# A change to a kernel

A Trainium2 kernel in Tile. Each change is traced through the code before it is run; then its result is given, and at the end why.

## The inputs

From the reference program:

~~~python
D_MODEL = 1024
BATCH = 1
SEQ = 256
DEPTH = 2
GRID_W = 64
CTX_LEN = 256
EPS = 1e-6
ROPE_BASE = 10000.0
MLA_HEADS = 8
MLA_NOPE = 64
MLA_ROPE = 32
MLA_V = 64
MLA_Q_RANK = 256
MLA_KV_RANK = 128
Q_BLOCK = 128
RET_HEADS = 4
RET_DK = 64
RET_DV = 128
RET_CHUNK = 128
GLA_HEADS = 4
GLA_DK = 64
GLA_DV = 128
GLA_GATE_RANK = 16
GLA_TAU = 16.0
GLA_CHUNK = 64
N_BRANCH = 3
BRANCH_W = 512
D_FF = 2816
N_EXPERTS = 8
TOP_K = 2
N_DENSE = (DEPTH + 1) // 2
N_MOE = DEPTH // 2
IN_SPLITS = (
    MLA_Q_RANK, MLA_KV_RANK, MLA_ROPE,
    RET_HEADS * RET_DK, RET_HEADS * RET_DK, RET_HEADS * RET_DV, RET_HEADS * RET_DV,
    GLA_HEADS * GLA_DK, GLA_HEADS * GLA_DK, GLA_HEADS * GLA_DV, GLA_HEADS * GLA_DV,
    2 * GLA_GATE_RANK,
    N_BRANCH * D_MODEL,
)
IN_TOTAL = sum(IN_SPLITS)
kernel_name = 'hybrid_mla_retnet_gla_moe_prefix_dit'
~~~

The reference program's inputs, by name, type and shape:

~~~text
x: float32 [1, 256, 1024]
c: float32 [1, 1024]
ctx: float32 [1, 256, 1024]
c_ctx: float32 [1024]
mod_w: float32 [2, 1024, 6144]
mod_b: float32 [2, 6144]
norm1_w: float32 [2, 1024]
norm2_w: float32 [2, 1024]
w_in: float32 [2, 1024, 6592]
mla_q_norm: float32 [2, 256]
mla_w_uq: float32 [2, 256, 768]
mla_kv_norm: float32 [2, 128]
mla_w_ukv: float32 [2, 128, 1024]
ret_decay_logit: float32 [2, 2, 4]
ret_norm_w: float32 [2, 512]
gla_w_gate: float32 [2, 2, 16, 256]
gla_b_gate: float32 [2, 2, 256]
gla_norm_w: float32 [2, 512]
w_branch: float32 [2, 3, 512, 1024]
w_out: float32 [2, 1024, 1024]
ffn_w_gate: float32 [1, 1024, 2816]
ffn_w_up: float32 [1, 1024, 2816]
ffn_w_down: float32 [1, 2816, 1024]
moe_router: float32 [1, 1024, 8]
moe_w_gate: float32 [1, 8, 1024, 2816]
moe_w_up: float32 [1, 8, 1024, 2816]
moe_w_down: float32 [1, 8, 2816, 1024]
final_norm_w: float32 [1024]
~~~

## The kernel

This version passes the check below. Parts that the changes do not touch are left out, as marked.

~~~python
from contextlib import ExitStack
import numpy as np
import concourse.bass as bass
import concourse.tile as tile
from concourse import mybir
F32 = mybir.dt.float32
F32R = mybir.dt.float32r
I32 = mybir.dt.int32
AF = mybir.ActivationFunctionType
OP = mybir.AluOpType
AX = mybir.AxisListType.X
D = 1024
KT = D // 128
CTX = 256
NT = 4
EPS = 1e-6
GRID_W = 64
IN_TOTAL = 6592
C_CQ, C_RQ, C_RK, C_RV, C_RG, C_GQ, C_GK, C_GV, C_GR, C_GZ, C_BG = (
    0, 416, 672, 928, 1440, 1952, 2208, 2464, 2976, 3488, 3520)
FF = 2816
NFT = FF // 128
NE = 8
MLA_SCALE = 96.0 ** -0.5
S1 = ((3, 2, 2), 5, 9)
S2 = ((15, 3, 2), 7, 3)
BIG = 4
AHEAD = 2
PACE = 1.9, 1.9, 1.9
# ... lines 30 to 33 left out
    def put(name, a):
        a = np.asarray(a, f).reshape(128, -1)
        off[name] = (sum(c.shape[1] for c in cols), a.shape[1])
        cols.append(a)
    put("ident", np.eye(128))
    def angles(pos, half):
        inv = (f(10000.0) ** (-np.arange(half, dtype=f) / f(half))).astype(f)
        ang = pos.astype(f)[:, None] * inv[None, :]
        return np.cos(ang).astype(f), np.sin(ang).astype(f)
# ... lines 43 to 46 left out
        cc, sc = angles(pos % GRID_W, 8)
# ... lines 48 to 61 left out
    same = (s_ // 64) == blk
    def rng(lo, hi):
        return ((s_ > lo) & (s_ <= hi)).astype(f)
# ... lines 65 to 67 left out
    def rng2(lo, hi):
        return ((s_ >= lo) & (s_ < hi)).astype(f)
# ... lines 70 to 86 left out
CST, COFF = _constants()
class Kern:
    def __init__(s, tc, A, out, dbg=None):
        s.tc, s.nc, s.A, s.out, s.dbg = tc, tc.nc, A, out, dbg or {}
        s.n = 0
        s.sz = {}
        s.usage = False
        s.nw, s.every = 0, 0
    def t(s, pool, shape, dt=F32, tag=None, bufs=None):
        s.n += 1
        b4 = int(np.prod(shape[1:])) * 4
        o = s.sz.get(tag, (0, 0))
        s.sz[tag] = (max(b4, o[0]), max(bufs or 1, o[1]))
        kw = {} if bufs is None else {"bufs": bufs}
        return pool.tile(list(shape), dt, name=f"{tag}_{s.n}", tag=tag, **kw)
    def ps(s, tag):
        return s.t(s.pp, [128, 512], F32, tag, s.psb[tag])
    def dump(s, name, ap):
        if name in s.dbg:
            s.nc.sync.dma_start(s.dbg[name], ap)
    def cst(s, name, shape=None):
        return s.cm[name]
    def consts(s, pool, names):
        o0 = COFF[names[0]][0]
        o1 = sum(COFF[names[-1]])
        c = s.t(pool, [128, o1 - o0], F32, "c_" + names[0], 1)
        s.nc.gpsimd.dma_start(c, s.A["cst"][:, o0:o1])
        for n in names:
            o, w = COFF[n]
            s.cm[n] = c[:, o - o0:o - o0 + w]
    def region(s, name):
        return s.tc.tile_pool(name=f"{name}{s.n}", bufs=1, reuse_waits="tile")
    def load(s, out, in_):
        s.last = s.nc.sync.dma_start(out, in_).ins
    def copy(s, eng, out, in_):
        if eng == "a":
            s.nc.scalar.copy(out, in_)
        else:
            s.nc.vector.tensor_copy(out, in_)
    def split(s, hi, lo, src):
        s.nc.scalar.copy(hi, src)
        s.nc.vector.tensor_tensor(lo, src, hi.bitcast(F32), OP.subtract)
# ... lines 129 to 148 left out
    def mm3(s, ps, l, r, first, last):
        m = s.nc.tensor.matmul
        m(ps, l[0], r[0], start=first, stop=False)
        m(ps, l[0], r[1], start=False, stop=False)
        m(ps, l[1], r[0], start=False, stop=last)
    def mmw(s, ps, items, first, last, wleft):
        m = s.nc.tensor.matmul
        ops = []
        for l, r in items:
            ops.append((l[0], r[0]))
            ops.append((l[0], r[1]) if wleft else (l[1], r[0]))
        for l, r in items:
            ops.append((l[1], r[0]) if wleft else (l[0], r[1]))
        for i, (l, r) in enumerate(ops):
            m(ps, l, r, start=first and i == 0, stop=last and i == len(ops) - 1)
    def rsqrt(s, out, v, n):
        s.nc.vector.tensor_scalar(v, v, EPS, None, OP.add)
        s.nc.gpsimd.tensor_tensor(out, v, s.mhalf[:, :n], OP.pow)
    def small(s, n, tag="sm"):
        return s.t(s.cp, [128, n], F32, f"{tag}{n}", 6)
    def start(s):
        nc, A = s.nc, s.A
# ... lines 171 to 176 left out
        s.vcol = cp.tile([128, 128], F32, name="vcol")
        s.vectors(nc.scalar, ("c", "c_ctx"))
        th = cp.tile([128, 16], F32, name="th")
        nc.scalar.activation(th, s.vcol[:, 0:16], AF.Tanh, scale=0.5)
        nc.vector.scalar_tensor_tensor(th, th, 1.0, s.vcol[:, 0:16], OP.add, OP.mult)
        s.cond = cp.tile([128, KT, 2], F32, name="cond")
# ... lines 183 to 186 left out
        s.mhalf = cp.tile([128, 8], F32, name="mhalf")
        nc.gpsimd.memset(s.mhalf, -0.5)
        s.ones32 = cp.tile([128, 32], F32, name="ones32")
# ... lines 190 to 206 left out
        ps = s.ps("tr")
        nc.tensor.transpose(ps[:, :n], rows[:n], s.ident[:n, :n])
        nc.vector.tensor_copy(s.vcol[:, r0:r0 + n], ps[:, :n])
    def head_norms(s):
        s.vectors(s.nc.gpsimd, ("mla_q_norm", "mla_kv_norm", "ret_norm_w", "gla_norm_w"))
        s.hn = s.cp.tile([128, 16], F32, name="hn")
        r0 = s.vrow["ret_norm_w"][0]
        s.nc.vector.tensor_scalar(s.hn, s.vcol[:, r0:r0 + 16], 0.5, None, OP.mult)
    def vc(s, name, l, per):
        r = s.vrow[name][0] + l * per
        return s.vcol[:, r:r + per]
    def mod_start(s):
        nc = s.nc
        rows = s.t(s.sb, [96, 128], F32, "t2", s.nt2)
        nc.scalar.dma_start(rows, s.A["mod_b"].rearrange("l (r p) -> (l r) p", p=128))
        ps = s.ps("tr")
        nc.tensor.transpose(ps[:, :96], rows, s.ident[:96, :96])
        s.bcol = s.cp.tile([128, 2, 48], F32, name="bcol")
        nc.vector.tensor_copy(s.bcol, ps[:, :96].rearrange("p (l r) -> p l r", l=2))
        s.modc = [s.cp.tile([128, 48, 2], F32, name=f"modc{l}") for l in range(2)]
        nc.gpsimd.memset(s.modc[1], 0.0)
        s.mdone, s.mchain, s.mrun = (0, 0), s.mod_chain(), True
    def mod_load(s, raw, l, c, n):
        s.load(raw, s.A["mod_w"][l].rearrange("(k p) c -> p k c", p=128)[:, :, c * 128:(c + n) * 128])
        return l, c, n, raw
    def mod_mm(s, l, c, n, raw):
        nc = s.nc
        ps = s.ps("mm")
        w = n * 128
        for k in range(KT):
            j = 32 * (k % 4)
            nc.tensor.matmul(ps[j:j + 32, :w], s.cond32[:, k, :], raw[:, k, :], start=(k < 4), stop=(k >= 4))
        part = s.t(s.sb, [128, 512], F32, "t2", s.nt2)
        nc.scalar.copy(part[:, :w], ps[:, :w])
        return l, c, n, part
    def mod_fin(s, l, c, n, part):
        nc = s.nc
        pt = s.ps("mm")
        for b in range(n):
            nc.tensor.matmul(pt[:, 2 * b:2 * b + 2], part[:, b * 128:(b + 1) * 128], s.cst("sel2"),
                             start=True, stop=True)
        nc.vector.tensor_tensor(s.modc[l][:, c:c + n, :], pt[:, :2 * n].rearrange("p (b s) -> p b s", b=n),
                                s.bcol[:, l, c:c + n].unsqueeze(2).to_broadcast([128, n, 2]), OP.add)
    def mod_chain(s):
        nc = s.nc
        def load(l, c, q):
            raw = s.t(s.sb, [128, 2, 512], F32, "mraw", 1)
            s.load(raw, s.A["mod_w"][l].rearrange("(k p) c -> p k c", p=128)[:, 2 * q:2 * q + 2, c * 128:c * 128 + 512])
            return raw
        def sums(acc, raw, q, m):
            for j in range(2):
                k = 2 * q + j
                for st in range(m):
                    f = s.cond[:, k, st:st + 1]
                    if k == 0:
                        nc.scalar.mul(acc[:, st], raw[:, j], f)
                    else:
                        nc.vector.scalar_tensor_tensor(acc[:, st], raw[:, j], f, acc[:, st], OP.mult, OP.add)
        def rows(acc, m):
            ps = s.ps("mm")
            w = m * 128
            for b in range(4):
                nc.tensor.matmul(ps[32 * b:32 * b + 32, :w], s.ones32, acc[:, :, b * 128:(b + 1) * 128],
                                 start=True, stop=True)
            part = s.t(s.sb, [128, 512], F32, "t2", s.nt2)
            nc.scalar.copy(part[:, :w], ps[:, :w])
            return part
        def cols(l, c, part, m):
            pt = s.ps("mm")
            for st in range(m):
                nc.tensor.transpose(pt[:, st * 128:(st + 1) * 128], part[:, st * 128:(st + 1) * 128], s.ident)
            nc.vector.tensor_tensor(s.modc[l][:, c:c + 4, :m],
                                    pt[:, :m * 128].rearrange("p (s b r) -> p b s r", s=m, r=32)[:, :, :, 0],
                                    s.bcol[:, l, c:c + 4].unsqueeze(2).to_broadcast([128, 4, m]), OP.add)
            s.mdone = (l, c + 4)
        todo = [(l, c) for l in range(2) for c in range(0, 48, 4) if (l, c) >= (0, 16)]
        raw = load(*todo[0], 0)
# ... lines 284 to 304 left out
    def tick(s):
        s.nw += 1
        if s.every and s.nw // s.every > (s.nw - 1) // s.every:
            s.trickle()
    def trickle(s):
        if s.mrun and next(s.mchain, "end") == "end":
            s.mrun = False
    def mod_until(s, l, c):
        while s.mdone < (l, c):
            next(s.mchain)
    def mod_scale(s, l, part, w, out=None, k0=0, k1=KT):
        out = s.t(s.cp, [128, KT, 2], F32, "cola", 2) if out is None else out
        n = k1 - k0
        s.nc.vector.scalar_tensor_tensor(out[:, k0:k1], s.modc[l][:, part * 8 + k0:part * 8 + k1], 1.0,
                                         w[:, k0:k1].unsqueeze(2).to_broadcast([128, n, 2]), OP.add, OP.mult)
        return out
    def mod_shift(s, l, part):
        return s.modc[l][:, part * 8:part * 8 + 8]
    def mod_rows(s, l, part, k, f=1.0, pool=None):
        nc = s.nc
        g = s.t(pool or s.rg, [128, 1024], F32, f"grow{k}", 1)
        for j in range(2):
            ps = s.ps("sc")
            for b in range(4):
                i = part * 8 + j * 4 + b
                nc.tensor.matmul(ps[:, b * 128:(b + 1) * 128], s.modc[l][:, i, k:k + 1].to_broadcast([128, 128]),
                                 s.ident, start=True, stop=True)
            nc.scalar.mul(g[:, j * 512:(j + 1) * 512], ps, f)
        return g
    def norm_xn(s, x, out):
        nc = s.nc
        v, r = s.small(1), s.small(1)
        nc.scalar.activation(out, x, AF.Square, scale=1.0 / 32.0, accum_out=v)
        s.rsqrt(r, v, 1)
        nc.vector.tensor_scalar(out, x, r, None, OP.mult)
        return r
    def norm_u(s, xn, tiles, a, b):
        u = s.u_tiles()
        for st in (1, 0):
            if (0 if st else 2) in tiles:
                for k in range(0, KT, 2):
                    s.u_part(u, xn, a, b, st, k)
        return u
    def u_tiles(s):
        return s.t(s.sb, [128, KT, 512], F32R, "uh", 1), s.t(s.sb, [128, KT, 512], F32R, "ul", 1)
# ... lines 350 to 353 left out
        ps = s.ps("tr")
# ... lines 355 to 367 left out
    def nat(s, chunks, n, act, tiles, evac, tag="mm"):
        kk = sum(c[3] for c in chunks)
        for t in tiles:
            ps = s.ps(tag)
            i = 0
            sl = slice(t * 128, (t + 1) * 128)
            for hi, lo, k0, nk in chunks:
                s.mmw(ps[:, :n], [((act[0][:, k0 + k, sl], act[1][:, k0 + k, sl]), (hi[:, k, :n], lo[:, k, :n]))
                                  for k in range(nk)], i == 0, i + nk == kk, False)
                i += nk
            evac(t, ps)
            s.tick()
    def tra(s, chunks, m0, M, act, c0, c1, ps=None):
        ps = s.ps("mm") if ps is None else ps
        kk = sum(c[3] for c in chunks)
        i = 0
        for hi, lo, k0, nk in chunks:
            s.mmw(ps[:M, c0:c1], [((hi[:, k, m0:m0 + M], lo[:, k, m0:m0 + M]),
                                   (act[0][:, k0 + k, c0:c1], act[1][:, k0 + k, c0:c1])) for k in range(nk)],
                  i == 0, i + nk == kk, True)
            i += nk
        s.tick()
        return ps
    def wcols(s, w, c0, n, scale=None, raws=None):
        K = w.shape[0] // 128
        v = w.rearrange("(k p) c -> p k c", p=128)
        step = min(K, max(1, 2048 // n))
        out = []
        for k0 in range(0, K, step):
            nk = min(step, K - k0)
            hi, lo = s.weight(v[:, k0:k0 + nk, c0:c0 + n], None if scale is None else scale[:, k0:k0 + nk], raws)
            out.append((hi, lo, k0, nk))
        return out
# ... lines 401 to 414 left out
    def s8(s, dt=F32, shape=(128, 4, 512)):
        return s.t(s.sb, shape, dt, "s8", s.ns8)
    def mla_in(s, l, u, TQ):
        nc, A = s.nc, s.A
# ... lines 419 to 450 left out
    def mla_up(s, l, TQ):
        nc, A = s.nc, s.A
# ... lines 453 to 457 left out
        cq = (s.cqh, s.cql)
        for t in range(NT):
            sl = slice(t * 128, (t + 1) * 128)
            if t in TQ:
# ... lines 462 to 472 left out
                if t >= 2:
                    s.rope(qn[:, :, 64:96], 8, 32, 8, s.cst("mcos")[:, (t - 2) * 32:(t - 1) * 32],
                           s.cst("msin")[:, (t - 2) * 32:(t - 1) * 32])
                for g in range(2):
                    pt = s.ps("tr")
# ... lines 478 to 487 left out
            s.copy("v", kn[:, :, 0:64], ps.rearrange("p (h d) -> p h d", d=64))
            nc.gpsimd.tensor_copy(kn[:, :, 64:96], s.kr[t].to_broadcast([128, 8, 32]))
            ps = s.ps("mm")
            s.mm3(ps, cs, (hv[:, :, 64:128], lv[:, :, 64:128]), True, True)
# ... lines 492 to 498 left out
    def mla_attn(s, qT, kT, vv, need_ctx):
# ... lines 500 to 504 left out
        for hp in range(4):
            po = s.ps("sc")
            for hh in range(2):
                h = hp * 2 + hh
                q, k = qT[h // 4][:, h % 4], kT[h // 4][:, h % 4]
                for q0, nk in streams:
# ... lines 511 to 513 left out
                        ps = s.ps("sc")
# ... lines 515 to 529 left out
                    for j in range(nk):
                        nc.tensor.matmul(po[hh * 64:hh * 64 + 64, q0 * 128:q0 * 128 + 256],
                                         vv[:, j, h * 64:(h + 1) * 64], pT[:, j, :],
                                         start=(j == 0), stop=(j == nk - 1))
            s.split(yh[:, hp, c0:], yl[:, hp, c0:], po[:, c0:])
        return yh, yl
    def silu_gate(s, l, c, o, u, TQ):
        nc = s.nc
        def evac(t, ps):
            th = s.t(s.sb, [128, 512], F32, "th", 4)
            nc.scalar.activation(th, ps, AF.Tanh, scale=0.5)
            nc.vector.scalar_tensor_tensor(th, th, 1.0, ps, OP.add, OP.mult)
            nc.vector.tensor_tensor(o[:, t], o[:, t], th, OP.mult)
        s.nat(s.wcols(s.A["w_in"][l], c, 512), 512, u, TQ, evac)
    def ret_in(s, l, u, TQ):
        nc, A = s.nc, s.A
        qkT = s.s8()
        def evac(t, ps):
            lo = 0 if t in TQ else 256
            x = s.t(s.sb, [128, 512], F32, "t2", s.nt2)
            s.copy("a", x[:, lo:], ps[:, lo:])
            if t >= 2:
                s.rope(x.rearrange("p (h d) -> p h d", d=64), 8, 64, 32,
                       s.cst("rcos")[:, (t - 2) * 64:(t - 1) * 64], s.cst("rsin")[:, (t - 2) * 64:(t - 1) * 64])
            pt = s.ps("tr")
            b0 = lo // 128
            for b in range(b0, 4):
                nc.tensor.transpose(pt[:, b * 128:(b + 1) * 128], x[:, b * 128:(b + 1) * 128], s.ident)
            s.copy("v", qkT[:, b0:, t * 128:(t + 1) * 128], pt[:, lo:].rearrange("p (b q) -> p b q", q=128))
        ch = s.wcols(A["w_in"][l], C_RQ, 512)
        for t in range(NT):
            lo = 0 if t in TQ else 256
            ps = s.ps("mm")
# ... lines 563 to 572 left out
    def ret_decay(s):
        nc = s.nc
        x = s.cp.tile([128, 16], F32, name="rdl")
        src = s.A["ret_decay_logit"].rearrange("l d h -> (l d h)").unsqueeze(0).to_broadcast([128, 16])
        nc.gpsimd.dma_start(x, src)
        e = s.cp.tile([128, 16], F32, name="rde")
        nc.scalar.activation(e, x, AF.Abs)
        nc.scalar.activation(e, e, AF.Exp, scale=-1.0)
        nc.scalar.activation(e, e, AF.Ln, bias=1.0)
        s.lg = s.cp.tile([128, 16], F32, name="rlg")
        nc.vector.scalar_tensor_tensor(s.lg, x, 0.0, e, OP.min, OP.subtract)
        s.lgn = s.cp.tile([128, 16], F32, name="rlgn")
        nc.vector.tensor_scalar(s.lgn, s.lg, -1.0, None, OP.mult)
        s.lg256 = s.cp.tile([128, 16], F32, name="rl256")
        nc.vector.tensor_scalar(s.lg256, s.lg, 256.0, None, OP.mult)
    def ret_head_D(s, l, h):
        nc = s.nc
        f, b = l * 8 + h, l * 8 + 4 + h
        d = s.cst("dist")
        D0 = s.t(s.rg, [128, 512], F32, "D", 3)
        D1 = s.t(s.rg, [128, 512], F32, "D", 3)
        tmp = s.t(s.sb, [128, 512], F32, "t2", s.nt2)
        nc.vector.tensor_scalar(tmp, d, 0.0, s.lg[:, f:f + 1], OP.max, OP.mult)
        nc.vector.tensor_scalar(D0, d, 0.0, s.lgn[:, b:b + 1], OP.min, OP.mult)
        nc.vector.tensor_tensor(D0, D0, tmp, OP.add)
        nc.scalar.activation(D0, D0, AF.Exp)
        nc.vector.scalar_tensor_tensor(D0, d, 0.0, D0, OP.is_equal, OP.add)
        t2 = s.t(s.sb, [128, 512], F32, "t2", s.nt2)
        nc.scalar.activation(D1, d, AF.Exp, bias=s.lg256[:, f:f + 1], scale=s.lg[:, f:f + 1])
        nc.scalar.activation(t2, d, AF.Exp, bias=s.lg256[:, b:b + 1], scale=s.lgn[:, b:b + 1])
        nc.gpsimd.tensor_tensor(D1, D1, t2, OP.add)
        return D0, D1
    def ret_core(s, l, qkT, rv, out, need_ctx):
        nc = s.nc
        T0 = 0 if need_ctx else 2
        for h in range(4):
# ... lines 609 to 615 left out
                ps = s.ps("sc")
# ... lines 617 to 621 left out
            O = s.ps("sc")
            for t in range(T0, NT):
                srcs = [(0, 0), (1, 1)] if t < 2 else [(2, 0), (3, 1), (4, 2), (5, 3)]
                q0 = (t % 2) * 128
                for i, (a, kt) in enumerate(srcs):
                    nc.tensor.matmul(O[:, t * 128:(t + 1) * 128], Am[:, a, q0:q0 + 128],
                                     rv[:, kt, h * 128:(h + 1) * 128], start=(i == 0), stop=(i == len(srcs) - 1))
            n = NT - T0
            st, mv, r = s.t(s.sb, [128, 4, 6], F32, "bst", 2), s.t(s.sb, [128, 4, 2], F32, "bmv", 2), s.small(4)
            for t in range(T0, NT):
                nc.vector.bn_stats(st[:, t], O[:, t * 128:(t + 1) * 128])
                nc.vector.bn_aggr(mv[:, t], st[:, t])
            var = s.small(4)
            nc.vector.tensor_scalar(var[:, T0:], mv[:, T0:, 1], EPS, None, OP.add)
            nc.gpsimd.tensor_tensor(r[:, T0:], var[:, T0:], s.mhalf[:, :n], OP.pow)
            for t in range(T0, NT):
                sl = slice(t * 128, (t + 1) * 128)
                nc.vector.tensor_scalar(out[:, t, h * 128:(h + 1) * 128], O[:, sl], mv[:, t, 0:1], r[:, t:t + 1],
                                        OP.subtract, OP.mult)
    def yT(s, y, tiles):
        nc = s.nc
        yh = s.s8(F32R)
        yl = s.s8(F32R)
        for t in tiles:
            pt = s.ps("tr")
            for b in range(4):
                nc.tensor.transpose(pt[:, b * 128:(b + 1) * 128], y[:, t, b * 128:(b + 1) * 128], s.ident)
            sl = slice(t * 128, (t + 1) * 128)
            s.split(yh[:, :, sl], yl[:, :, sl], pt.rearrange("p (b q) -> p b q", q=128))
        return yh, yl
    def gla_in(s, l, u, TQ):
        nc, A = s.nc, s.A
        c0 = TQ[0] * 128
        gzw = s.s8(F32, (33, 2, 512))
        gz, wg = gzw[:, 0], gzw[:, 1]
        nc.gpsimd.memset(gz[32:33], 1.0)
        nc.gpsimd.memset(wg, 0.0)
        for d in range(2):
            nc.gpsimd.dma_start(wg[16 * d:16 * d + 16, 256 * d:256 * d + 256], A["gla_w_gate"][l, d])
        nc.gpsimd.dma_start(wg[32:33, :], A["gla_b_gate"][l].rearrange("d c -> (d c)").unsqueeze(0))
        ps = s.tra(s.wcols(A["w_in"][l], C_GZ, 32), 0, 32, u, 0, 512)
        s.copy("a", gz[0:32], ps[0:32])
        la, e = s.s8(), s.s8()
        for t in range(NT):
            ps = s.ps("mm")
            nc.tensor.matmul(ps, gz[:, t * 128:(t + 1) * 128], wg, start=True, stop=True)
            nc.scalar.activation(e[:, t], ps, AF.Abs)
            nc.vector.tensor_scalar(la[:, t], ps, 0.0, None, OP.min)
        nc.scalar.activation(e, e, AF.Exp, scale=-1.0)
        nc.scalar.activation(e, e, AF.Ln, bias=1.0)
        nc.vector.tensor_tensor(la, la, e, OP.subtract)
        gqk = s.s8()
        ch = s.wcols(A["w_in"][l], C_GQ, 512)
        for m in range(4):
            a = c0 if m < 2 else 0
            ps = s.tra(ch, m * 128, 128, u, a, 512)
            if m < 2:
                nc.scalar.mul(gqk[:, m, a:], ps[:, a:], 0.125)
            else:
                s.copy("a", gqk[:, m, a:], ps[:, a:])
        gv = s.s8()
        s.nat(s.wcols(A["w_in"][l], C_GV, 512), 512, u, range(NT), lambda t, ps: s.copy("a", gv[:, t], ps))
        return la, gqk, gv
    def gla_states(s):
        S = []
        for d in range(2):
            S.append([])
            for p in range(2):
                S[d].append([])
                for v in range(2):
                    x = s.t(s.rg, [128, 256], F32, f"S{d}{p}{v}", 1)
                    s.nc.gpsimd.memset(x, 0.0)
                    S[d][p].append(x)
        return S
    def gla_core(s, la, gqk, gv, out, need_ctx):
        nc = s.nc
        S = s.gla_states()
        order = {0: [0, 1, 2, 3], 1: [1, 0, 3, 2]}
        ver = [0, 0]
        seen = [0, 0]
        pre = {}
        def prep(t, d, q_on):
            r = []
            buf = s.s8(F32, (128, 2, 5, 128))
            for p in range(2):
                pa = s.ps("sc")
                w = 512 if q_on else 256
                nc.tensor.matmul(pa[:, :w], la[:, t, d * 256 + p * 128:d * 256 + (p + 1) * 128],
                                 s.cst(f"gm{d}")[:, :w], start=True, stop=True)
                ex = s.t(s.rg, [128, 5, 128], F32, "gex", 2)
                nc.scalar.activation(ex[:, :w // 128].rearrange("p a b -> p (a b)"), pa[:, :w], AF.Exp)
                sl = slice(t * 128, (t + 1) * 128)
                q, k = gqk[:, p, sl], gqk[:, 2 + p, sl]
                dec = s.t(s.sb, [128, 1], F32, "gdec", 8)
                e = 127 if d == 0 else 0
                nc.gpsimd.tensor_copy(dec, ex[:, 0, e:e + 1])
                kk = buf[:, p, 0:2]
                qq = off = None
                if q_on:
                    nc.scalar.activation(ex[:, 4], pa[:, 256:384], AF.Exp, scale=-1.0)
                    qq = buf[:, p, 2:4]
                    nc.vector.tensor_tensor(qq, q.unsqueeze(1).to_broadcast([128, 2, 128]), ex[:, 0:3:2], OP.mult)
                    nc.vector.tensor_tensor(kk, k.unsqueeze(1).to_broadcast([128, 2, 128]), ex[:, 1:5:3], OP.mult)
                    off = buf[:, p, 4]
                    a, b = (slice(64, 128), slice(0, 64)) if d == 0 else (slice(0, 64), slice(64, 128))
                    nc.gpsimd.tensor_tensor(off[:, a], q[:, a], ex[:, 3, a], OP.mult)
                    nc.gpsimd.tensor_tensor(off[:, b], k[:, b], ex[:, 3, b], OP.mult)
                else:
                    nc.vector.tensor_tensor(kk[:, 0], k, ex[:, 1], OP.mult)
                r.append((qq, kk, off, dec))
            pre[t, d] = r
        def update(t, d):
            r = pre[t, d]
            pt = s.ps("tr")
            for p in range(2):
                nc.tensor.transpose(pt[:, p * 128:(p + 1) * 128], r[p][1][:, 0], s.ident)
            kn = s.t(s.rg, [128, 256], F32, "gkn", 2)
            s.copy("a", kn, pt[:, :256])
            pd = s.ps("sc")
            for p in range(2):
                nc.tensor.matmul(pd[:, p * 256:(p + 1) * 256], kn[:, p * 128:(p + 1) * 128],
                                 gv[:, t, p * 256:(p + 1) * 256], start=True, stop=True)
            o, n = S[d], seen[d]
            for p in range(2):
                old, new = o[p][n % 2], o[p][(n + 1) % 2]
                for h in range(2):
                    ps_, fs = slice(64 * h, 64 * h + 64), slice(128 * h, 128 * h + 128)
                    src = pd[ps_, p * 256 + 128 * h:p * 256 + 128 * h + 128]
                    if n == 0:
                        s.copy("v", new[ps_, fs], src)
                    else:
                        nc.vector.scalar_tensor_tensor(new[ps_, fs], old[ps_, fs], r[p][3][ps_, 0:1], src,
                                                       OP.mult, OP.add)
            seen[d] += 1
        def state(d):
            return None if seen[d] == 0 else [S[d][p][seen[d] % 2] for p in range(2)]
        def output(t, sts):
            am = s.t(s.rg, [128, 4, 128], F32, "gA", 1)
            v4 = lambda x: x.rearrange("p (h q) -> p h q", h=4)
            for g in range(2):
                X = s.ps("sc")
                pb = 64 * g
                for p in range(2):
# ... lines 765 to 772 left out
                    nc.tensor.matmul(X[64:128, o:o + 64], of[:, 64:128], of[:, 0:64], start=True, stop=True)
                ab = s.t(s.sb, [128, 512], F32, "t2", s.nt2).rearrange("p (h q) -> p h q", h=2)
                nc.vector.tensor_tensor(ab, X.rearrange("p (h q) -> p h q", h=2),
                                        s.cst("mfb").unsqueeze(1).to_broadcast([128, 2, 256]), OP.mult)
                nc.gpsimd.tensor_tensor(am[:, g::2], ab[:, :, 0:128], ab[:, :, 128:256], OP.add)
            O = s.ps("sc")
            for p in range(2):
# ... lines 780 to 786 left out
                for h in (2 * p, 2 * p + 1):
                    nc.tensor.matmul(O[:, h * 128:(h + 1) * 128], am[:, h], gv[:, t, h * 128:(h + 1) * 128],
                                     start=False, stop=True, skip_group_check=True)
            sq = s.t(s.sb, [128, 512], F32, "t2", s.nt2)
            nc.scalar.activation(sq, O, AF.Square, scale=128.0 ** -0.5)
            v, r = s.small(4), s.small(4)
# ... lines 793 to 821 left out
    def gates(s, l, i, half, u, c0):
        ths = []
        wg = s.wcols(s.A["w_in"][l], C_BG + i * 1024 + half * 512, 512)
        for m in range(4):
            ps = s.tra(wg, m * 128, 128, u, c0, 512)
            th = s.t(s.sb, [128, 512], F32, "th", 4)
            s.nc.scalar.activation(th[:, c0:], ps[:, c0:], AF.Tanh, scale=0.5)
            ths.append(th)
        return ths
    def branch(s, l, i, y, u, z, c0, scale, first, ths):
        nc, A = s.nc, s.A
        for half in range(2):
            if half:
                ths = s.gates(l, i, 1, u, c0)
            wb = s.wcols(A["w_branch"][l, i], half * 512, 512, scale)
            for m in range(4):
                th = ths[m]
                ps = s.tra(wb, m * 128, 128, y, c0, 512)
                zz = z[half][:, m, c0:]
                if first:
                    nc.vector.scalar_tensor_tensor(zz, th[:, c0:], 1.0, ps[:, c0:], OP.add, OP.mult)
                else:
                    nc.vector.scalar_tensor_tensor(th[:, c0:], th[:, c0:], 1.0, ps[:, c0:], OP.add, OP.mult)
                    nc.vector.tensor_tensor(zz, zz, th[:, c0:], OP.add)
    def zsplit(s, z, c0):
        zh, zl = [], []
        for half in range(2):
            h, lo = s.s8(F32R), s.s8(F32R)
            for m in range(4):
                s.split(h[:, m, c0:], lo[:, m, c0:], z[half][:, m, c0:])
            zh.append(h)
            zl.append(lo)
        return zh, zl
    def gated_add(s, x, ps, g):
        tmp = s.t(s.sb, [128, 512], F32, "t2", s.nt2)
        s.nc.vector.tensor_tensor(tmp, ps, g, OP.mult)
        s.nc.vector.tensor_tensor(x, x, tmp, OP.add)
    def out_proj(s, l, z, x, g, tiles):
        A = s.A
# ... lines 861 to 873 left out
    def ffn(s, v, x, g):
        nc, A = s.nc, s.A
        wg, wu, wd = A["ffn_w_gate"][0], A["ffn_w_up"][0], A["ffn_w_down"][0]
        dv = wd.rearrange("(k p) c -> p k c", p=128)
        for f0, nf in [(0, 2)] + [(f, 4) for f in range(2, NFT, 4)]:
            hh, hl = s.s8(F32R), s.s8(F32R)
            for m in range(nf):
                if m % 2 == 0:
                    G = s.wcols(wg, (f0 + m) * 128, 256)
                    U = s.wcols(wu, (f0 + m) * 128, 256)
# ... lines 884 to 888 left out
                else:
                    pg = s.tra(G, o, 128, v, 0, 512)
                    pu = s.tra(U, o, 128, v, 0, 512)
                h = s.t(s.sb, [128, 512], F32, "t2", s.nt2)
                nc.scalar.activation(h, pg, AF.Silu)
                nc.vector.tensor_tensor(h, h, pu, OP.mult)
                s.split(hh[:, m], hl[:, m], h)
            W = [s.weight(dv[:, f0:f0 + nf, half * 512:(half + 1) * 512]) for half in range(2)]
            last = f0 + nf == NFT
            order = [(t, half) for t in range(NT) for half in range(2)]
            if not last:
                order.sort(key=lambda o: o[1])
# ... lines 901 to 907 left out
    def route(s, xn, x_tiles, a, b):
        nc, A = s.nc, s.A
        rw = s.rw
        lt = s.ps("sc")
# ... lines 912 to 930 left out
        L = s.t(s.rg, [128, 2, NE], F32, "lg", 1)
# ... lines 932 to 948 left out
        pp = s.ps("sc")
# ... lines 950 to 967 left out
    def order(s):
        nc = s.nc
        V, N = s.V, NE - 1
        W = s.W = s.t(s.hp, [128, 6, NE], F32, "W", 1)
# ... lines 972 to 990 left out
    def background(s):
        if s.bg:
            try:
                next(s.bg[0])
            except StopIteration:
                s.bg.pop(0)
    def finish(s):
        while s.bg:
            s.background()
    def onehots(s, iota, pos, gate, name):
        nc = s.nc
        OH, OHT = [], s.t(s.rg, [128, 256], F32R, name + "t", 2)
        gs = s.t(s.rg, [128, 1], F32, name + "g", 3)
        for i in range(2):
            oh = s.t(s.rg, [128, 128], F32R, name, 2)
            nc.vector.tensor_scalar(oh, iota, pos[:, i], None, OP.is_equal)
            OH.append(oh)
        yield OH, OHT, gs
        pt = s.ps("tr").bitcast(F32R)
# ... lines 1010 to 1017 left out
    def dispatch(s, st, pos, gate, extra):
        nc = s.nc
        st["extra"] = extra
        xh, xl = s.xs
        one = s.onehots(s.cst("iota"), pos, gate, "oh")
        OH, st["oht"], st["gs"] = next(one)
        if extra:
            one2 = s.onehots(s.cst("iota4"), pos, gate, "oi")
            OH2, st["oht2"], st["gs2"] = next(one2)
            u2 = st["u2"] = s.t(s.rg, [128, KT, 32], F32, "u2", 1)
# ... lines 1028 to 1036 left out
        for half in range(2):
            for oh, n in [(OH, 128)] + ([(OH2, 32)] if extra else []):
                ps = s.ps("sc")
                for i in range(2):
                    for x in (xh, xl):
                        nc.tensor.matmul(ps[:n], oh[i][:, :n], x[i][:, half * 512:(half + 1) * 512],
                                         start=(i == 0 and x is xh), stop=(i == 1 and x is xl))
                xg = s.t(s.sb, [128, 512], F32, "t2", s.nt2)
                nc.scalar.copy(xg[:n], ps[:n])
                yield
# ... lines 1047 to 1049 left out
                if n == 128:
                    uf = s.t(s.sb, [128, 512], F32, "t2", s.nt2).rearrange("p (q c) -> p q c", q=4)
                for q in range(4):
                    k = half * 4 + q
                    nc.scalar.activation(u2[:, k] if n == 32 else uf[:, q], pt[:, q * n:(q + 1) * n], AF.Identity,
                                         bias=s.mb[:, k, 0:1], scale=s.ma[:, k, 0:1])
                if n == 128:
                    s.split(uh[:, half * 4:half * 4 + 4], ul[:, half * 4:half * 4 + 4], uf)
                yield
    def moe_weights(s, n, expert):
        prev = None
        def down(wd, f0):
            for half in range(2):
                yield wd[:, f0:min(f0 + 4, NFT), half * 512:(half + 1) * 512]
# ... lines 1064 to 1076 left out
    def ahead(s, raws):
        while len(s.wq) <= AHEAD:
            src = next(s.wgen, None)
            if src is None:
                break
            r = []
            s.wq.append((s.weight(src, None, r), r))
        w, r = s.wq.pop(0)
        if raws is not None:
            raws += r
        return w
    def gate_up(s, st, f0):
# ... lines 1089 to 1093 left out
        for w in range(2):
            raws = [] if st["extra"] else None
            ps = s.ps("mm")
            for k0 in range(0, KT, 4):
                hi, lo = s.ahead(raws)
                s.mmw(ps[:, :n], [((u[0][:, k0 + k], u[1][:, k0 + k]), (hi[:, k, :n], lo[:, k, :n]))
                                  for k in range(4)], k0 == 0, k0 + 4 == KT, False)
            pss.append(ps)
            s.background()
            if raws:
# ... lines 1104 to 1112 left out
                else:
                    nc.scalar.activation(x[:v], ps[:v, :128], AF.Silu)
                ext.append(x)
        if ext:
            pt = s.ps("tr")
            nc.tensor.transpose(pt[:, :v], ext[1][:v], s.ident[:v, :v])
            h2 = s.t(s.rg, [128, 4, 32], F32, "h2", 2)
            nc.vector.tensor_copy(h2[:, :nf].rearrange("p m c -> p (m c)"), pt[:, :v])
        th = s.t(s.sb, [128, 512], F32, "t2", s.nt2)
        h = s.t(s.sb, [128, 512], F32, "t2", s.nt2)
        nc.scalar.activation(th[:, :n], pss[0][:, :n], AF.Silu)
        nc.vector.tensor_tensor(h[:, :n], th[:, :n], pss[1][:, :n], OP.mult)
        return st, f0, nf, h, h2 if ext else None
    def hidden(s, st, f0, nf, h, h2):
        nc = s.nc
        pt = s.ps("tr")
        for m in range(nf):
            nc.tensor.transpose(pt[:, m * 128:(m + 1) * 128], h[:, m * 128:(m + 1) * 128], s.ident)
        hb = s.t(s.rg, [128, 2, 4, 128], F32R, "hh", 3)
        hh, hl = hb[:, 0], hb[:, 1]
        s.split(hh[:, :nf], hl[:, :nf], pt[:, :nf * 128].rearrange("p (m c) -> p m c", c=128))
        return st, f0, nf, hh, hl, h2
    def down(s, st, f0, nf, hh, hl, h2):
# ... lines 1136 to 1153 left out
        if f0 + nf == NFT:
            yb = s.s8(F32R, (128, 2, 2, 512))
            st["y"] = yb[:, 0], yb[:, 1]
            for half in range(2):
                h, lo = yb[:, 0, half], yb[:, 1, half]
                nc.scalar.mul(h, st["Y"][half], st["gs"])
                nc.vector.scalar_tensor_tensor(lo, st["Y"][half], st["gs"], h.bitcast(F32), OP.mult, OP.subtract)
            if st["extra"]:
                a = st["acc"].rearrange("p a b -> p (a b)")
                nc.vector.tensor_scalar(a, a, st["gs2"], None, OP.mult)
    def combine(s, st, first):
        nc = s.nc
        yh, yl = st["y"]
        for i in range(2):
            sl = slice(i * 128, (i + 1) * 128)
            for half in range(2):
                ps = s.ps("mm")
                nc.tensor.matmul(ps, st["oht"][:, sl], yh[:, half], start=True, stop=False)
                nc.tensor.matmul(ps, st["oht"][:, sl], yl[:, half], start=False, stop=not st["extra"])
                if st["extra"]:
                    nc.tensor.matmul(ps, st["oht2"][:, sl].bitcast(F32), st["acc"][:, half], start=False, stop=True)
                av = s.acc[i][:, half * 512:(half + 1) * 512]
                if first:
                    nc.scalar.copy(av, ps)
                else:
                    nc.vector.tensor_tensor(av, av, ps, OP.add)
                yield
    def layer(s, l, u, TQ):
        c0 = TQ[0] * 128
        need_ctx = l == 0
        with s.region("mla") as s.rg:
            s.consts(s.rg, ["mcos", "msin"])
            s.mla_in(l, u, TQ)
            q, k, v = s.mla_up(l, TQ)
            y = s.mla_attn(q, k, v, need_ctx)
        g = s.gates(l, 0, 0, u, c0)
        rv = s.s8()
        s.nat(s.wcols(s.A["w_in"][l], C_RV, 512), 512, u, range(NT), lambda t, ps: s.copy("a", rv[:, t], ps))
        qkT = s.ret_in(l, u, TQ)
        z = [s.s8(), s.s8()]
        s.branch(l, 0, y, u, z, c0, None, True, g)
        if l == 0:
            s.ret_decay()
        with s.region("ret") as s.rg:
            s.consts(s.rg, ["dist"])
            o = s.s8()
            s.ret_core(l, qkT, rv, o, need_ctx)
        s.silu_gate(l, C_RG, o, u, TQ)
        s.dump(f"yb{l}", o)
        la, gqk, gv = s.gla_in(l, u, TQ)
        g = s.gates(l, 1, 0, u, c0)
        y = s.yT(o, TQ)
        s.branch(l, 1, y, u, z, c0, s.hn[:, l * 4:l * 4 + 4], False, g)
        with s.region("gla") as s.rg:
            s.consts(s.rg, ["gm0", "gm1", "mfb"])
            o = s.s8()
            s.gla_core(la, gqk, gv, o, need_ctx)
        s.silu_gate(l, C_GR, o, u, TQ)
        s.dump(f"yc{l}", o)
        g = s.gates(l, 2, 0, u, c0)
        y = s.yT(o, TQ)
        s.branch(l, 2, y, u, z, c0, s.hn[:, 8 + l * 4:8 + l * 4 + 4], False, g)
        return s.zsplit(z, c0)
    def run(s, stop=None):
        tc, nc, A = s.tc, s.nc, s.A
        es = ExitStack()
        s.cp = es.enter_context(tc.tile_pool(name="const", bufs=1))
        s.pp = es.enter_context(tc.tile_pool(name="ps", bufs=1, space=bass.MemoryType.PSUM))
        s.psb = {"mm": 3, "tr": 2, "sc": 3}
        s.es = es
        with es:
            s.phase1()
            s.phase2()
    def pools(s, name, rb, nt2, ns8):
        es = ExitStack()
        s.sb = es.enter_context(s.tc.tile_pool(name="sb" + name, bufs=1, reuse_waits="tile"))
        s.ring = es.enter_context(s.tc.tile_pool(name="ring" + name, bufs=1, reuse_waits="tile"))
        s.rb, s.nt2, s.ns8 = rb, nt2, ns8
        return es
    def phase1(s):
        nc, A = s.nc, s.A
        with s.pools("1", *S1):
            x = s.load_x()
            s.start()
            s.mod_start()
            xn = s.norm_all(x, range(NT))
            u = s.u_tiles()
            sh, w = s.mod_shift(0, 0), s.vc("norm1_w", 0, 8)
            a = s.t(s.cp, [128, KT, 2], F32, "cola", 2)
            pend = []
            for c in range(0, KT + 4, 2):
                if c < KT:
                    new = [s.mod_mm(*s.mod_load(s.s8(F32, (128, KT, 256)), 0, p + c, 2)) for p in (0, 8)]
                if 2 <= c <= KT:
                    for x in pend:
                        s.mod_fin(*x)
                    s.mod_scale(0, 1, w, out=a, k0=c - 2, k1=c)
                pend = new
                if c >= 4:
                    for st in (1, 0):
# ... lines 1254 to 1256 left out
            with s.region("mod") as s.mp:
                with s.tc.issue_after(s.last):
                    s.consts(s.cp, ["rcos", "rsin"])
                    z = s.layer(0, u, list(range(NT)))
                s.xp = s.es.enter_context(s.tc.tile_pool(name="xres", bufs=1, side="right", reuse_waits="tile"))
                with s.region("ffn") as s.rg:
# ... lines 1263 to 1266 left out
                    g = [s.mod_rows(0, 2, k, 0.5) for k in range(2)]
                    s.out_proj(0, z, x, g, list(range(NT)))
                    for t in range(NT):
                        s.dump(f"x1_{t}", x[t])
                    s.mod_until(0, 40)
                    a = s.mod_scale(0, 4, s.vc("norm2_w", 0, 8))
                    s.mod_until(0, 48)
                    g = [s.mod_rows(0, 5, k) for k in range(2)]
                    v = s.norm_u(s.norm_all(x, range(NT)), list(range(NT)), a, s.mod_shift(0, 3))
                    s.ffn(v, x, g)
                s.mod_until(1, 16)
            for t in range(NT):
                s.dump(f"x2_{t}", x[t])
            a = s.mod_scale(1, 1, s.vc("norm1_w", 1, 8))
            u = s.norm_u(s.norm_all(x, range(NT)), list(range(NT)), a, s.mod_shift(1, 0))
            with s.region("mod") as s.mp:
                s.every, s.mrun = PACE[2], True
                z = s.layer(1, u, [2, 3])
                s.mod_until(1, 40)
                with s.region("out") as s.rg:
                    g = {0: s.mod_rows(1, 2, 0, 0.5)}
                    s.out_proj(1, z, x, g, [2, 3])
                    for t in range(2, NT):
                        s.dump(f"x3_{t}", x[t])
                    s.mod_until(1, 48)
# ... lines 1292 to 1294 left out
    def phase2(s):
        nc, A = s.nc, s.A
        x = s.x
        with s.region("hold") as s.hp:
            s.consts(s.hp, ["upper", "iota", "iota4", "place", "tie", "cap", "elt"])
            s.ones = s.t(s.hp, [128, 128], F32, "ones", 1)
            nc.gpsimd.memset(s.ones, 1.0)
            s.identr = s.t(s.hp, [128, 128], F32R, "identr", 1)
            nc.vector.tensor_copy(s.identr, s.ident)
            s.rw = s.t(s.hp, [128, KT, NE], F32, "rw", 1)
            nc.gpsimd.dma_start(s.rw, A["moe_router"][0].rearrange("(k p) e -> p k e", p=128))
            g = s.mod_rows(1, 5, 0, pool=s.hp)
            s.moe(x)
            with s.pools("4", (1, 1, 1), 2, 2), s.region("fin") as s.rg:
# ... lines 1309 to 1311 left out
                fw = s.t(s.rg, [128, 1024], F32, "fw", 1)
                nc.gpsimd.dma_start(fw, A["final_norm_w"].unsqueeze(0).to_broadcast([128, 1024]))
                o = s.norm_all(x, (2, 3))
                for i in range(2):
# ... lines 1316 to 1319 left out
    def load_ctx(s, x):
        xt = s.s8(F32, (128, 2, 1024))
        s.load(xt, s.A["ctx"][0].rearrange("(t p) c -> p t c", p=128))
        x[0], x[1] = xt[:, 0], xt[:, 1]
    def load_x(s, pool=None):
        x = {}
        s.load_ctx(x)
        xt = s.s8(F32, (128, 2, 1024)) if pool is None else s.t(pool, [128, 2, 1024], F32, "xres", 1)
        s.load(xt, s.A["x"][0].rearrange("(t p) c -> p t c", p=128))
        x[2], x[3] = xt[:, 0], xt[:, 1]
        return x
    def norm_all(s, x, tiles):
        xn = {}
        for t in tiles:
            if t % 2 == 0:
                xt = s.s8(F32, (128, 2, 1024))
            xn[t] = xt[:, t % 2]
            s.norm_xn(x[t], xn[t])
        return xn
    def moe(s, x):
# ... lines 1340 to 1342 left out
        at = s.t(s.hp, [128, 2, 1024], F32, "acc", 1)
        s.acc = [at[:, 0], at[:, 1]]
        with s.pools("2", *S2), s.region("moe") as s.rg:
# ... lines 1346 to 1348 left out
            for i in range(2):
                s.split(xh[i], xl[i], xn[i])
            def start(p):
                st = {}
                W, c = (s.V, NE - 1) if p == 0 else (s.W, p)
                s.bg.append(s.dispatch(st, W[:, 2:4, c:c + 1], W[:, 0:2, c:c + 1], p == BIG))
                return st
            s.bg = []
# ... lines 1357 to 1361 left out
            for p in range(NE):
                st = nxt
                for f0 in range(0, NFT, 4):
# ... lines 1365 to 1367 left out
                    if prev:
                        s.down(*prev)
                        if f0 == 0:
                            s.bg.append(s.combine(prev[0], p == 1))
                    prev = s.hidden(*g)
                s.finish()
            s.down(*prev)
            s.bg.append(s.combine(prev[0], False))
            s.finish()
        W = s.W
        over = s.t(s.hp, [128, 2, NE], F32, "over", 1)
        nc.vector.tensor_tensor(W[:, 4], W[:, 4], s.cst("cap"), OP.subtract)
        nc.vector.tensor_scalar(W[:, 4], W[:, 4], 0.0, None, OP.max)
        nc.vector.tensor_tensor(W[:, 2:4], W[:, 2:4], s.cst("cap").unsqueeze(1).to_broadcast([128, 2, NE]),
                                OP.subtract)
        ci = s.t(s.hp, [128, 3, NE], I32, "ci", 1)
        nc.vector.reduce_max(over[:, 0, 0:1], W[:, 4], axis=AX)
# ... lines 1385 to 1387 left out
        def value(i, hi, why):
            return nc.values_load(ci[0:1, i, 0:1], min_val=0, max_val=hi, skip_runtime_bounds_check_because=why)
        with s.tc.If(value(2, 256, "a count of at most 256 tokens") > 0):
            with s.tc.For_i(0, NE, 1):
                with s.tc.If(value(0, 256, "a count of at most 256 tokens") > 0):
                    with s.pools("3", *S2), s.region("moe") as s.rg:
                        st, prev = {}, None
                        we = value(1, NE - 1, "an expert's number")
                        s.wq, s.wgen = [], s.moe_weights(1, lambda p: we)
                        s.bg.append(s.dispatch(st, W[:, 2:4, 0:1], W[:, 0:2, 0:1], False))
                        s.finish()
                        for f0 in range(0, NFT, 4):
# ... lines 1400 to 1403 left out
                        s.down(*prev)
                        s.bg.append(s.combine(st, False))
                        s.finish()
                nc.vector.tensor_copy(rot, W)
# ... lines 1408 to 1410 left out
_INS = ['x', 'c', 'ctx', 'c_ctx', 'mod_w', 'mod_b', 'norm1_w', 'norm2_w', 'w_in', 'mla_q_norm', 'mla_w_uq',
# ... lines 1412 to 1414 left out
def kernel(**inputs):
# ... lines 1416 to 1418 left out
    arrays, A = {}, {}
    for name in _INS + ["cst"]:
        a = CST if name == "cst" else np.ascontiguousarray(inputs[name])
        if name == "c":
            a = a.reshape(-1)
        arrays[f"in_{name}_dram"] = a
        A[name] = nc.dram_tensor(f"in_{name}_dram", a.shape, mybir.dt.from_np(a.dtype), kind="ExternalInput").ap()
    out = nc.dram_tensor("out_0_dram", (1, 256, 1024), F32, kind="ExternalOutput").ap()
# ... lines 1427 to 1431 left out
~~~

## The check

Each version is built for the chip and then run in the instruction-level simulator with its race detector on. The run must end, and the outputs must be finite and agree with the reference within bounds. A version can fail by a data race, a semaphore race, a deadlock, NaN or inf, wrong values, a read of memory that it has not written, or a refusal by the build. The simulator fills memory that was never written with NaN and refuses most reads of bytes that still belong to an earlier tile. Tile gives a tile its slot at its first write; tiles of one tag take their slots in the order in which the code first writes them, while other ready work may be reordered; a deadlock over slots is found when the kernel is built.

## Change 1, to the kernel above

~~~diff
--- before.py
+++ after.py
@@ -669,7 +669,11 @@
             nc.vector.tensor_scalar(la[:, t], ps, 0.0, None, OP.min)
         nc.scalar.activation(e, e, AF.Exp, scale=-1.0)
         nc.scalar.activation(e, e, AF.Ln, bias=1.0)
-        nc.vector.tensor_tensor(la, la, e, OP.subtract)
+        lh, ll = s.s8(F32R), s.s8(F32R)
+        for t in range(NT):
+            nc.vector.tensor_tensor(la[:, t], la[:, t], e[:, t], OP.subtract)
+            s.split(lh[:, t], ll[:, t], la[:, t])
+        la = lh, ll
         gqk = s.s8()
         ch = s.wcols(A["w_in"][l], C_GQ, 512)
         for m in range(4):
@@ -696,6 +700,13 @@
     def gla_core(s, la, gqk, gv, out, need_ctx):
         nc = s.nc
         S = s.gla_states()
+        gm = []
+        for d in range(2):
+            x = s.t(s.sb, [128, 512], F32, "t2", s.nt2)
+            o = COFF[f"gm{d}"][0]
+            nc.gpsimd.dma_start(x, s.A["cst"][:, o:o + 512])
+            gm.append(s.t(s.rg, [128, 512], F32R, f"gm{d}", 1))
+            nc.gpsimd.tensor_copy(gm[d], x)
         order = {0: [0, 1, 2, 3], 1: [1, 0, 3, 2]}
         ver = [0, 0]
         seen = [0, 0]
@@ -706,8 +717,9 @@
             for p in range(2):
                 pa = s.ps("sc")
                 w = 512 if q_on else 256
-                nc.tensor.matmul(pa[:, :w], la[:, t, d * 256 + p * 128:d * 256 + (p + 1) * 128],
-                                 s.cst(f"gm{d}")[:, :w], start=True, stop=True)
+                for i in range(2):
+                    nc.tensor.matmul(pa[:, :w], la[i][:, t, d * 256 + p * 128:d * 256 + (p + 1) * 128],
+                                     gm[d][:, :w], start=(i == 0), stop=(i == 1))
                 ex = s.t(s.rg, [128, 5, 128], F32, "gex", 2)
                 nc.scalar.activation(ex[:, :w // 128].rearrange("p a b -> p (a b)"), pa[:, :w], AF.Exp)
                 sl = slice(t * 128, (t + 1) * 128)
@@ -1205,7 +1217,7 @@
         y = s.yT(o, TQ)
         s.branch(l, 1, y, u, z, c0, s.hn[:, l * 4:l * 4 + 4], False, g)
         with s.region("gla") as s.rg:
-            s.consts(s.rg, ["gm0", "gm1", "mfb"])
+            s.consts(s.rg, ["mfb"])
             o = s.s8()
             s.gla_core(la, gqk, gv, o, need_ctx)
         s.silu_gate(l, C_GR, o, u, TQ)
~~~

### Trace

1. Hunks in order.
 - gla_in: the single subtract over `la` becomes four subtracts on `la[:, t]`. Each is followed by `s.split` into `lh`, `ll`, two new F32R tiles of tag `s8`, and the name `la` becomes the pair.
 - gla_core head: per direction, one F32 `t2` tile is loaded from `cst` by the gpsimd queue, then copied by gpsimd to an F32R tile of tag `gm0` or `gm1` in the region.
 - prep: one matmul becomes two accumulating ones into `pa`, tag `sc`.
 - layer: `consts` loads only `mfb`.

2. Does `split` read finished values? VectorE writes `la[:, t]`. `nc.scalar.copy(hi, src)` reads it, and the vector subtract reads both `src` and `hi.bitcast(F32)`. These are tracked tile accesses, so Tile adds the waits. For t = 0 the slice is 512 wide, for t = 3 likewise, and all four slices of `lh`, `ll` are written before prep reads them. `e` was fully written by the Exp and Ln activations over the whole tile. No stale byte appears here.

3. Are values kept? hi is the rounded log-gate and lo the remainder, so hi + lo carries nearly all of `la`. gm is rounded once and has no low part, so its entries must be exact in F32R. The lines that build gm are left out. Its use as exponents' sum selector (`ex[:, 0, e:e+1]` is a chunk decay), with the mask beside it in `mfb`, fits small exact numbers. Nothing printed points to a loss, though the entries cannot be confirmed.

4. Are the new gm operands legal and written? The DMA has F32 on both sides, so it makes no cast. `COFF[name][0]` is the offset, and 512 columns match the largest `[:, :w]`, w = 512. The gpsimd copy is SBUF to SBUF, and GpSimd touches no PSUM. It waits for the DMA through the tile dependency. `x` is 2048 bytes in a `t2` slot, five slots in phase 1, and it frees after the copy. `gm0` and `gm1` have distinct tags with one buffer each and stay alive through the region. The local `o` is an integer there, and `update` binds its own `o`.

5. The PSUM pair: for w = 512 the output is exactly one 2 KiB bank. i = 0 has start True, stop False; i = 1 has start False, stop True. The Trainium skill's PSUM page says the first matmul clears the written bits and the next adds where they are set. Both write the same columns with nothing between them in that bank, so the sum is lh·gm + ll·gm. Both operands of each matmul are F32R. The group is sound.

6. Space: the region loses two 512-column constants (4096 bytes) and gains two tiles of 2048 bytes. `s8` keeps its slot count, since `s.ns8` = 9 in both versions. The growth in bytes is zero, so the cost falls on the number of live `s8` tiles.

7. Live `s8` tiles in gla_in: `z[0]`, `z[1]` and ret's `o` (still read by yT) make 3. Adding `gzw`, `la`, `e` makes 6, and `lh`, `ll` makes 8. `gqk` is the ninth. `gv` takes the slot of `gzw`, whose last reader is the fourth gate matmul, or that of the old `la` or `e`, whose last readers are the splits and the subtracts. None of those readers depends on `gv`. Does this part block? No: it fills nine and moves on.

8. yT after gla_in: `z` 2, `o` 1, `lh`, `ll` 2, `gqk`, `gv` 2 give 7, and `yh`, `yl` give 9. The transposes and branch 1 need no further `s8` tile, since the gates use tag `th` and the weights come through the weight path. `o`, `yh`, `yl` then free. This closes at exactly nine.

9. gla_core: `z` 2, `lh`, `ll` 2, `gqk`, `gv` 2 and the new `o` 1 make 7 held. `lh`, `ll` are read by every prep to the end, `gqk` likewise, and `gv` by every update and output. `z` is needed by branch 2. So `buf = s.s8(F32, (128, 2, 5, 128))` has 9 − 7 = 2 slots. Before the change the held set was `z` 2, `la`, `gqk`, `gv`, `o` = 6, leaving 3.

10. How many bufs must live together? `order = {0: [0, 1, 2, 3], 1: [1, 0, 3, 2]}`. The forward scan visits 0 then 1, and the backward scan visits 1 then 0. An output of chunk t takes a query side and a key side from each direction, kept in `pre[t, d]`. It also needs the states of both directions as they stand before t.
 - Output 0 needs pre[0,0], pre[0,1], and the backward state after update(1,1), which reads pre[1,1].
 - Output 1 needs pre[1,1], pre[1,0], and the forward state after update(0,0), which reads pre[0,0].

11. By hand with two slots, first pair: prep(0,0) takes slot A and prep(1,1) slot B. Both updates run. Output 0 now needs prep(0,1), a third buf. A is still to be read by output 0, and B by output 1. Output 0 cannot run before prep(0,1) is written, and output 1 cannot run before prep(1,0) is written. Starting from output 1 gives the mirror image. Whichever chunk goes first, three bufs are live, unless a buf is prepared a second time. In layer 1, chunks 2 and 3 in orders 2,3 and 3,2 form the same shape.

12. Is a second preparation possible? The driver and part of `output` are left out (lines 793 to 821, 765 to 772, 780 to 786). The printed facts are that prep stores `pre[t, d]` once per key, `update` reads it from the dictionary, and the `gdec` tag has 8 buffers, room for four preps of two. This resembles results kept from update to output. The three slots free before the change equal the minimum of step 11. The omitted driver remains the one uncertainty.

13. What does Tile do then? The first write of the third buf waits for the release of one of two bufs. That release waits for an output reading the third buf itself, or for the other output, which reads a fourth buf that needs a slot too. Reordering cannot break this, because the held tiles have genuine later readers. The cycle over slots is found when the kernel is built.

14. Weighing: the arithmetic, PSUM group, DMA order and operand kinds close. The fault expected first is slot starvation of tag `s8` in gla_core, met in layer 0 before anything is simulated. It would be the same on every schedule if each prep is made once. The forecast is a deadlock over slots at build time, with the unseen driver as the reservation.

Verdict before the run: it deadlocks (chance of passing: 14 in 100).

### Result

The version deadlocked.

~~~text
DeadlockException: Deadlock detected!
Tile s8_778_3784 (needed by I-3795, InstTensorTensor from kernel.py::739) is waiting for a slot of tag 's8' of pool 'sb1' (bufs=9); all of that tag's slots are held by s8_454_1895, s8_455_1896, s8_585_2664, s8_586_2665, s8_587_2678, s8_602_2815, s8_687_3457, s8_758_3710, s8_768_3747.
Tile sc_795_3852 (needed by I-3853, InstMatmult from kernel.py::721) is waiting for a slot of tag 'sc' of pool 'ps' (bufs=3); all of that tag's slots are held by sc_786_3810, sc_788_3822, sc_790_3834.
Tile wh_855_4243 (needed by I-4247, InstActivation from kernel.py::145) is waiting for a slot of tag 'wh' of pool 'ring1' (bufs=2); all of that tag's slots are held by wh_831_4073, wh_835_4083.
Tile raw_869_4336 (needed by I-4337, InstDMACopy from kernel.py::120) is waiting for a slot of tag 'raw' of pool 'ring1' (bufs=3); all of that tag's slots are held by raw_857_4245, raw_858_4251, raw_868_4332.
Tile mraw_878_4407 (needed by I-4408, InstDMACopy from kernel.py::120) is waiting for a slot of tag 'mraw' of pool 'sb1' (bufs=1); all of that tag's slots are held by mraw_861_4289.
Tile macc_877_4402 (needed by I-4403, InstActivation from kernel.py::262) is waiting for a slot of tag 'macc' of pool 'mod73' (bufs=1); all of that tag's slots are held by macc_828_4062.
If the tiles on a line above must be live at the same time, raise bufs= for their tag or give some of them another tag.
  line 1439, in kernel: with tile.TileContext(nc) as tc:
~~~

## Trying a fix

Steps 9 to 13 found it: `s8_778_3784` is the third `buf`; nine slots are held, `s8_758_3710` and `s8_768_3747` being earlier bufs, `s8_585_2664` and `s8_586_2665` the pair `lh, ll`. The repair must return one slot, so splitting moves into `prep`.

~~~diff
--- before.py
+++ after.py
@@ -670,9 +670,5 @@
         nc.scalar.activation(e, e, AF.Exp, scale=-1.0)
         nc.scalar.activation(e, e, AF.Ln, bias=1.0)
-        lh, ll = s.s8(F32R), s.s8(F32R)
-        for t in range(NT):
-            nc.vector.tensor_tensor(la[:, t], la[:, t], e[:, t], OP.subtract)
-            s.split(lh[:, t], ll[:, t], la[:, t])
-        la = lh, ll
+        nc.vector.tensor_tensor(la, la, e, OP.subtract)
         gqk = s.s8()
         ch = s.wcols(A["w_in"][l], C_GQ, 512)
@@ -715,9 +711,11 @@
             r = []
             buf = s.s8(F32, (128, 2, 5, 128))
+            ls = s.t(s.sb, [128, 2, 256], F32R, "t2", s.nt2)
+            s.split(ls[:, 0], ls[:, 1], la[:, t, d * 256:(d + 1) * 256])
             for p in range(2):
                 pa = s.ps("sc")
                 w = 512 if q_on else 256
                 for i in range(2):
-                    nc.tensor.matmul(pa[:, :w], la[i][:, t, d * 256 + p * 128:d * 256 + (p + 1) * 128],
+                    nc.tensor.matmul(pa[:, :w], ls[:, i, p * 128:(p + 1) * 128],
                                      gm[d][:, :w], start=(i == 0), stop=(i == 1))
                 ex = s.t(s.rg, [128, 5, 128], F32, "gex", 2)
~~~

One F32 `la` stays held, so six `s8` tiles are live beside the bufs and three slots remain, as in the passing kernel. The split pair fills one 2048-byte `t2` slot, adds no bytes and dies after the matmuls of its own `prep`. Five `t2` slots should cover it beside the mod chain's tile. What remains is the unrun arithmetic: `gm` entries not exact in F32R would give wrong values. Chance of passing: 88 in 100.

The patched version passed the check.

The passing run confirms that one `s8` slot back was enough and that the `t2` pair fits; it was not run on a chip. The patch cures the starvation for the check and keeps the paired F32R matmuls, giving up only the split made ahead in `gla_in`. Naming the holders rests partly on allocation order. The first try's "third `buf`" is the third of those then live, not of the first chunk pair.

## Why change 1 failed

A tile keeps its `s8` slot from its first write to its last reader, and the nine slots must cover every tile live at once. The check's text gives the first write; that the slot is held to the last reader agrees with the list of holders. Before the change one `la` left three slots for `buf` once `out` was written. The pair leaves two.

On a chip. The build stops while the instructions are being ordered, so no program exists and nothing reaches a chip.

The trace in hindsight. The forecast of the trace was right. Steps 10 and 13 decided it, with step 9's count as it stands once `out` has its slot: two long-lived split tiles leave two slots where three bufs must live.

Step 9's "the new `o` 1 make 7 held" is false for the first pair: `o` has no slot before its first write, so 6 are held and 3 bufs fit. Step 11's premise "By hand with two slots, first pair" therefore fails, although output 0 does need a third buf. The tile names place the block at the second pair, chunks 2 and 3.

Step 12 rested on the left-out driver. Tile numbers 700 to 757 fit four preps, four updates and two outputs, 4×7 + 4×3 + 2×9 = 58, which speaks against a second preparation, though the driver itself is not printed. Step 3's exactness of the rounded `gm` in F32R is settled only as far as the patched version, which keeps it, met the bounds.

To carry over. When a change adds a tile to a shared tag or keeps one there longer, as a high and low pair in place of one tile does, recount that tag's live tiles at each phase that it touches, counting each tile from its first write to its last reader, and compare with `bufs`.
